# A change to a kernel

A Trainium2 kernel in raw Bass. Each change is traced through the code before it is run; then its result is given, and at the end why.

## The inputs

From the reference program:

~~~python
D_MODEL = 1024
BATCH = 1
SEQ = 256
DEPTH = 1
N_META = 16
EPS = 1e-6
N_BRANCH = 4
POOL_WINDOWS = (2, 4, 8, 16)
POOL_GROUP = 64
POOL_W = POOL_GROUP * 4
MLA_HEADS = 8
QK_NOPE = 64
QK_ROPE = 32
V_DIM = 64
Q_RANK = 256
KV_RANK = 128
ROPE_THETA = 10000.0
MLA_W = MLA_HEADS * V_DIM
Q_BLOCK = 128
CONF_W = 256
CONF_K = 31
SC_W = 256
SC_K = 3
IN_SPLITS = (POOL_W, POOL_W,
             Q_RANK, KV_RANK, QK_ROPE, MLA_W,
             2 * CONF_W, CONF_W,
             3 * SC_W, SC_W,
             N_BRANCH * D_MODEL)
IN_W = sum(IN_SPLITS)
DEPTH_2 = 2
N_MIXERS = 4
HEAD_DIM = 128
CHUNK = 64
GLA_HEADS = 4
GLA_DK = D_MODEL // 2 // GLA_HEADS
GLA_DV = D_MODEL // GLA_HEADS
GLA_GATE_RANK = 16
GLA_GATE_NORMALIZER = 16.0
GLA_COLS = (GLA_HEADS * GLA_DK, GLA_HEADS * GLA_DK, GLA_HEADS * GLA_DV, GLA_HEADS * GLA_DV, GLA_GATE_RANK)
MOBA_HEADS = D_MODEL // HEAD_DIM
MOBA_BLOCK = 256
MOBA_TOPK = 3
MOBA_QCHUNK = 16
MOBA_COLS = (D_MODEL, D_MODEL, D_MODEL)
def setup_inputs(seed=0):
    out = dict(first_inputs(seed))
    for name, value in second_inputs(seed + 1).items():
        if name != "x":
            out[name + "_2"] = value
    return out
def setup_inputs(seed=0):
    import zlib
    import numpy as np
    out = dict(_drawn_inputs(seed))
    spreads = {}
    factors = {'gate_bias': 8.0,
     'q_norm_g': 8.0,
     'kv_norm_g': 7.212,
     'conf_dw_b': 4.417,
     'conf_ln_g': 9.215,
     'conf_ln_b': 20.518,
     'gla_b_gk_2': 8.0,
     'gla_norm_g_2': 26.012,
     'pool_scale': 6.572}
    for name, (base, spread) in spreads.items():
        noise = np.random.default_rng([zlib.crc32(name.encode()), seed]).standard_normal(out[name].shape)
        drawn = base * np.exp(spread * noise) if base else spread * noise
        out[name] = __import__('jax').numpy.asarray(drawn.astype(out[name].dtype))
    for name, factor in factors.items():
        out[name] = (out[name] * factor).astype(out[name].dtype)
    return out
~~~

## The kernel

This version passes the check below. Parts that the changes do not touch are left out, as marked.

~~~python
from contextlib import ExitStack
import numpy as np
import concourse.bass as bass
import concourse.mybir as mybir
F32 = mybir.dt.float32
F32R = mybir.dt.float32r
I32 = mybir.dt.int32
ALU = mybir.AluOpType
ACT = mybir.ActivationFunctionType
AX = mybir.AxisListType
P = 128
ROWS, META, DM = 256, 16, 1024
KEYS = ROWS + META
TILES, KC = ROWS // P, DM // P
EPS, LN_EPS = 1e-6, 1e-5
ALPHA = (2.0 * 2) ** 0.25
SLOT, RING, LEAD = 1024, 4, 3
HEADS, NOPE, ROPE, VD = 8, 64, 32, 64
QK = NOPE + ROPE
CONF_K, SC_K = 31, 3
GLA_H, DK, DV, CH = 4, 128, 256, 64
NCH = ROWS // CH
FFN = 2816
FCH = FFN // P
# ... lines 25 to 37 left out
FIRST, COUNT, TOTAL = {}, {}, 0
for _name, _n in STAGES:
    FIRST[_name], COUNT[_name] = TOTAL, _n
    TOTAL += _n
OUTS = ["z%d" % _i for _i in range(13)]
OUTS += ["gate_sc%d" % _i for _i in range(4)]
for _u, _b in (("sc", "pool"), ("pool", "conf")):
    for _i in (0, 2):
# ... lines 46 to 54 left out
OUT = {_n: _i for _i, _n in enumerate(OUTS)}
MISC = ["vec"] + ["x0_%d" % _i for _i in range(KC)] + ["ssq_kv", "ssq_cq"]
MISC += ["uq%d" % _i for _i in range(4)] + ["kn%d" % _i for _i in range(8)] + ["vt%d" % _i for _i in range(3)]
MISC += ["pool", "krs", "krc"] + ["qs%d" % _i for _i in range(4)] + ["conf_mean", "conf_var"]
for _h in range(HEADS + 2):
    MISC += (["s%d" % _h] if _h < HEADS else []) + (["pt%d" % (_h - 2), "pm%d" % (_h - 2)] if _h >= 2 else [])
MISC += ["x1_%d" % _i for _i in range(4)] + ["la0", "la1", "sg0", "sg1", "ke0", "ke1"]
# ... lines 62 to 72 stand in the diff
            ("gla_b_gk_2", 4)]
VEC, VEC_N = {}, 0
for _name, _n in VEC_ROWS:
    VEC[_name] = VEC_N
    VEC_N += _n
S0, S1 = META + P, META + ROWS
CONST = {}
CONST_N = 0
for _name, _n in [("ident", P), ("ones", P), ("mask_mla", S0 + S1), ("mask_moba", P + ROWS), ("cos", KEYS),
                  ("sin", KEYS), ("swap", ROPE), ("inv_freq", 1), ("sign", 1)]:
    CONST[_name] = CONST_N
    CONST_N += _n
def constants():
# ... lines 86 to 103 left out
    swap = np.roll(np.eye(ROPE, dtype=np.float32), ROPE // 2, axis=1)
    put("swap", slice(0, ROPE), swap)
    put("swap", rope, swap)
    inv2 = np.power(np.float32(500000.0), -np.arange(0, 32, 2, dtype=np.float32) / np.float32(32)).astype(np.float32)
# ... lines 108 to 113 stand in the diff
    def number(self, ahead=0):
        return self.at + ahead if self.loop is None else self.loop * self.body + (self.at + ahead)
    def ring(self, ahead=0):
        return (self.at + ahead) % RING
# ... lines 118 to 120 left out
def over_slots(eng, first, count, loops=None, body=RING):
    groups = count // body if loops is None else loops
    done = 0
    if groups >= 2:
# ... lines 125 to 127 left out
        done = body * groups
    for j in range(done, count):
        yield Slot(first + j, j, None)
def hybrid_stack(nc, d, out):
    with ExitStack() as ctx:
        cursor = [(nc.sbuf_base + 63) // 64 * 64]
        def place(name, cols, dt=F32):
            cols = [cols] if isinstance(cols, int) else list(cols)
            t = nc.alloc_sbuf_tensor_at(name, [P] + cols, dt, offset=cursor[0])
            cursor[0] += (int(np.prod(cols)) * 4 + 31) // 32 * 32
            return t
        staged = place("staged", [RING, SLOT])
        w_hi = place("w_hi", [RING, SLOT], F32R)
        w_lo = place("w_lo", [RING, SLOT], F32R)
# ... lines 142 to 150 left out
        trig = place("trig", [2, ROWS])
        w_gk = place("w_gk", GLA_H * DK)
        head_gain = place("head_gain", DV)
        ssq = place("ssq", 8)
        rs = place("rs", [3, 8])
# ... lines 156 to 158 left out
        neg_max = place("neg_max", [2, 2])
        sums = place("sums", [2, 2])
# ... lines 161 to 208 left out
        scores = place("scores", [2, S0 + S1])
        probs = place("probs", [2, S0 + S1])
# ... lines 211 to 237 left out
        gg = place("gg", [TILES, GLA_H * DV])
# ... lines 239 to 246 left out
        h_hi = place("h_hi", [FCH, ROWS], F32R)
        h_lo = place("h_lo", [FCH, ROWS], F32R)
# ... lines 249 to 254 left out
        mq = place("mq", [HEADS, ROWS])
        mk = place("mk", [HEADS, ROWS])
        mv = place("mv", [TILES, DM])
        mscores = place("mscores", [2, P + ROWS])
# ... lines 259 to 264 stand in the diff
        flat_gates = gates[:].rearrange("p c r -> p (c r)")
        m_rows, meta_h = flat_gates[0:META, 0:DM], flat_gates[0:META, DM:2 * DM]
        pos_i = kr_t[0:ROPE, 0:ROWS].bitcast(I32)
# ... lines 268 to 270 left out
        acc = ctx.enter_context(nc.psum_tensor("acc", [P, 2, 2, 512], F32))
        misc = ctx.enter_context(nc.psum_tensor("misc", [P, 4, 512], F32))
        def sem(name):
            return ctx.enter_context(nc.semaphore(name))
        landed = [sem("landed%d" % i) for i in range(RING)]
        rounded, split, weights_used = sem("rounded"), sem("split"), sem("weights_used")
        evacuated = [sem("evacuated%d" % i) for i in range(2)]
        bank_full = [sem("bank_full%d" % i) for i in range(4)]
        bank_read = [sem("bank_read%d" % i) for i in range(4)]
        dve_chain, act_chain, pool_chain = sem("dve_chain"), sem("act_chain"), sem("pool_chain")
# ... lines 281 to 287 stand in the diff
            "m_probs", "m_ready", "m_rounded", "m_split", "max_ready", "meta_cleared",
            "mk_roped", "mla_loaded", "mo_rounded", "mq_roped", "norm_loaded", "normed",
# ... lines 290 to 296 left out
        def cst(name, n, rows=slice(0, P)):
            return const[rows, CONST[name]:CONST[name] + n]
        ident, ones = cst("ident", P), cst("ones", P)
        def pair(name):
            return OUT[name] % 2
        def await_out(eng, name):
            eng.wait_ge(evacuated[OUT[name] % 2], OUT[name] // 2 + 1)
        def bank(name):
            return misc[:, BANK[name] % 4, :]
        def await_full(eng, name):
            eng.wait_ge(bank_full[BANK[name] % 4], BANK[name] // 4 + 1)
        def await_read(eng, name):
            eng.wait_ge(bank_read[BANK[name] % 4], BANK[name] // 4 + 1)
        def read_sem(name):
            return bank_read[BANK[name] % 4]
        def slot_done(eng, stage, index):
            eng.wait_ge(weights_used, FIRST[stage] + index + 1)
# ... lines 314 to 408 left out
        def _(pe):
# ... lines 410 to 415 left out
            def exact(dst, st_hi, st_lo, mv_hi, mv_lo, start, stop):
                pe.matmul(dst, st_hi, mv_hi, start=start, stop=False)
                pe.matmul(dst, st_hi, mv_lo, start=False, stop=False)
                return pe.matmul(dst, st_lo, mv_hi, start=False, stop=stop)
# ... lines 420 to 431 left out
            def t_stage(first, count, out0, mv_hi, mv_lo, halves=2, body=RING):
                for sl in over_slots(pe, first, count, body=body):
                    o = out0 + sl.index // 2
                    if sl.index % 2 == 0:
                        if sl.loop is not None:
                            pe.wait_ge(evacuated[o % 2], sl.loop * (body // 4) + o // 2)
                        elif o >= 2:
                            pe.wait_ge(evacuated[o % 2], o // 2)
                    t_slot(sl, o % 2, sl.index % 2, mv_hi, mv_lo, halves=halves,
                           first=sl.index % 2 == 0, last=sl.index % 2 == 1)
# ... lines 442 to 485 left out
                        mm.then_inc(s["tile0_done"], 1)
            def open_bank(name):
                u = BANK[name]
                if u >= 4:
                    pe.wait_ge(bank_read[u % 4], u // 4)
                return misc[:, u % 4, :]
            def filled(ins, name):
                ins.then_inc(bank_full[BANK[name] % 4], 1)
# ... lines 494 to 707 left out
            for hd in range(GLA_H):
                for half, chunks in (("a", (0, 1)), ("b", (2,))):
                    b = open_bank("upd%d%s" % (hd, half))
                    for n in chunks:
                        mm = pe.matmul(b[:, n % 2 * DV:n % 2 * DV + DV], ke_half[:, n % 2, hd * TILES + n // 2, :],
# ... lines 713 to 717 left out
            for hd in range(GLA_H - 2, GLA_H):
                await_read(pe, "upd%da" % hd)
                await_read(pe, "upd%db" % hd)
            for j in range(4):
                b = open_bank("o%d" % j)
                t = j // 2
                for i in range(2):
                    hd = j % 2 * 2 + i
                    dst = b[:, i * DV:(i + 1) * DV]
                    rows = slice(t * P, t * P + P)
                    pe.matmul(dst, intra[:, hd * TILES + t, :], gv[:, t, hd * DV:(hd + 1) * DV], start=True, stop=False)
                    if t == 1:
                        pe.matmul(dst, qd_half[:, 0, hd, rows], state[:, hd, 1, :], start=False, stop=False)
                    mm = pe.matmul(dst, qd_half[:, 1, hd, rows], state[:, hd, 2 * t, :], start=False, stop=True)
# ... lines 732 to 739 stand in the diff
                            tr = pe.transpose(b[:, c * ROWS + t * P:c * ROWS + t * P + P],
                                              gg[:, t, (2 * j + c) * P:(2 * j + c) * P + P], ident)
                    filled(tr, "ot%d" % j)
# ... lines 743 to 749 stand in the diff
            def swiglu(layer):
                tag = "gu%d" % layer
                t_first(FIRST[tag], tag + "_0", "x2" if layer == 0 else "x4", 2 + 4 * layer)
# ... lines 753 to 766 stand in the diff
                    ready(Slot(FIRST[tag] + k, k, None))
                for n in names:
                    open_out(n)
# ... lines 770 to 799 stand in the diff
                filled(pe.matmul(b[:, P:P + ROWS], mq[:, i, P:ROWS], mk[:, i, :], start=True, stop=True), "ms%d" % i)
            def moba_turn(i):
                pe.wait_ge(s["m_probs"], i + 1)
                b = open_bank("mt%d" % i)
                for c in range(3):
                    tr = pe.transpose(b[:, c * P:(c + 1) * P], mprobs[:, i % 2, c * P:(c + 1) * P], ident)
                filled(tr, "mt%d" % i)
            pe.wait_ge(s["mq_roped"], 4)
# ... lines 808 to 823 stand in the diff
                await_read(pe, "mt%d" % i)
                dst = acc[:, pair(name), i % 2, :]
                cols = slice(i * HD, (i + 1) * HD)
# ... lines 827 to 829 left out
            n_product("moba_out", mo_hi, mo_lo, lambda q: await_out(pe, "moba_heads%d" % q))
            swiglu(1)
        @block.scalar
        def _(act):
            chained = [0]
            def link(ins):
                chained[0] += 1
                ins.then_inc(act_chain, 1)
                act.wait_ge(act_chain, chained[0])
# ... lines 839 to 847 left out
            def copy_out(dst, src, name, func=ACT.Copy, **kw):
                nc.scalar.activation(dst, src, func, **kw).then_inc(evacuated[OUT[name] % 2], 1)
# ... lines 850 to 931 left out
            for before, b in (("sc", "pool"), ("pool", "conf")):
                for h in range(2):
                    lead(Slot(FIRST["y_%s%d" % (before, h)], 0, None))
                    stage = "gate_%s%d" % (b, h)
                    for sl in over_slots(act, FIRST[stage], 4, loops=0):
# ... lines 937 to 943 left out
                        if stage == "gate_conf0" and sl.index == 2:
                            act.wait_ge(s["conf_zn"], 1)
                            nc.scalar.activation(conf_sq[:, 0, :], conv[:, 0, :], ACT.Sigmoid, bias=col("conf_ln_b", 0))
                            nc.scalar.activation(conf_sq[:, 1, :], conv[:, 1, :], ACT.Sigmoid,
                                                 bias=col("conf_ln_b", 1)).then_inc(s["conf_sig"], 1)
# ... lines 949 to 951 left out
            def mla_probsT(i):
                await_full(act, "pt%d" % i)
                nc.scalar.copy(probsT[:, i % 2, :], bank("pt%d" % i)[:, 0:3 * P]).then_inc(read_sem("pt%d" % i), 1)
                await_full(act, "pm%d" % i)
                nc.scalar.copy(metaT[0:META, i % 2, :], bank("pm%d" % i)[0:META, 0:ROWS]).then_inc(read_sem("pm%d" % i), 1)
            def mla_u_hi(i):
                await_out(act, "heads%d" % i)
                nc.scalar.copy(u_mla_hi[:, i, :], u_mla[:, i, :]).then_inc(s["u_mla_rounded"], 1)
            act.wait_ge(s["meta_cleared"], 1)
# ... lines 961 to 975 stand in the diff
                    b, name = g // 2, "gate_mla%d" % (g // 2)
                    slot_done(act, "gate_mla%d" % (g // 4), g % 4)
                    await_out(act, "y_conf%d" % b)
                    func = ACT.Identity if b < 3 else ACT.Sigmoid
# ... lines 980 to 985 stand in the diff
            mla_u_hi(3)
# ... lines 987 to 991 left out
            def squares(t, hf):
                k = 2 * t + hf
                return nc.scalar.activation(junk[:, k * 512:(k + 1) * 512], acc[:, pair("w_o%d" % hf), t, :], ACT.Square,
                                            accum_out=ssq[:, k:k + 1])
# ... lines 996 to 1003 left out
                    act.wait_ge(s["tile0_done"], TAILS["w_o"])
# ... lines 1005 to 1062 left out
            for sl in over_slots(act, FIRST["gla_g"], 8, loops=0):
# ... lines 1064 to 1076 left out
                if sl.index == 4:
                    junk1 = e_inv[:].rearrange("p h r -> p (h r)")
                    junk2 = e_end[:].rearrange("p h r -> p (h r)")
                    for j in range(4):
                        await_full(act, "o%d" % j)
                        for i in range(2):
                            k = 2 * j + i
                            dst = (junk1 if k < 4 else junk2)[:, k % 4 * DV:(k % 4 + 1) * DV]
                            nc.scalar.activation(dst, bank("o%d" % j)[:, i * DV:(i + 1) * DV], ACT.Square,
                                                 accum_out=ssq[:, k:k + 1]).then_inc(s["o_ssq"], 1)
                if sl.index == 7:
                    round_gated(0)
# ... lines 1089 to 1098 stand in the diff
                for sl in over_slots(act, FIRST[tag], COUNT[tag]):
                    lead(sl)
                    og = OUT[tag + "_0"]
                    if sl.index == 1:
                        act.wait_ge(weights_used, sl.number(1))
                        nc.scalar.activation(h_gate[:], acc[:, og % 2, :, 0:ROWS], ACT.Silu).then_inc(evacuated[og % 2], 1)
                    if sl.index == 3:
                        act.wait_ge(evacuated[(og + 1) % 2], sl.loop + ((og + 1) // 2 + 1))
                        nc.scalar.copy(h_hi[:, bass.ds(sl.loop * 2, 2), :], hidden[:]).then_inc(s["h_rounded"], 1)
# ... lines 1108 to 1150 left out
        def _(dve):
# ... lines 1152 to 1156 left out
            def link(ins):
                dve.wait_ge(dve_chain, count(ins))
# ... lines 1159 to 1270 left out
            def conv_taps(lo, hi):
                for j in range(lo, hi):
                    k = CONF_K - 1 - j
                    for c in range(2):
                        w = col("conf_dw_w", 2 * k + c)
                        if j == 0:
                            ins = nc.vector.tensor_scalar(conv[:, c, :], glu[:, c, META:KEYS], w, col("conf_dw_b", c),
                                                          ALU.mult, ALU.add)
                        else:
                            r0 = max(0, j - META)
                            dve.wait_ge(dve_chain, conv_last[c])
                            ins = nc.vector.scalar_tensor_tensor(conv[:, c, r0:], glu[:, c, META + r0 - j:KEYS - j], w,
                                                                 conv[:, c, r0:], ALU.mult, ALU.add)
                        if j == CONF_K - 1 and c == 1:
                            dve.wait_ge(dve_chain, conv_last[0])
                            ins.then_inc(s["conv_done"], 1)
                        else:
                            conv_last[c] = count(ins)
# ... lines 1289 to 1307 left out
            def two_heads(a):
                return a.unsqueeze(1).to_broadcast([ROPE, 2, ROWS])
# ... lines 1310 to 1318 left out
            def rotate(t, q, name, sin, cos):
                await_full(dve, name)
                read(nc.vector.tensor_tensor(t, bank(name)[q.start_partition():q.start_partition() + ROPE, :]
                                             .rearrange("p (h r) -> p h r", h=2), two_heads(sin), ALU.mult), name)
                link(nc.vector.tensor_tensor(q, q, two_heads(cos), ALU.mult))
                await_read(dve, name)
                return nc.vector.tensor_tensor(q, q, t, ALU.add)
            def rotate_queries(pairs):
                dve.wait_ge(s["kr_roped"], 1)
                for j in pairs:
                    t = rope_t[rope, :].rearrange("p (h r) -> p h r", h=2)
                    rotate(t, qT[rope, 2 * j:2 * j + 2, :], "qs%d" % j, cst("sin", KEYS, rope)[:, META:],
                           cst("cos", KEYS, rope)[:, META:]).then_inc(s["q_roped"], 1)
                    dve.wait_ge(s["q_roped"], j + 1)
            for sl in over_slots(dve, 0, COUNT["z"], loops=0):
                lead(sl)
                if sl.at == 1:
                    trig_reduce()
                if sl.at == 6:
# ... lines 1338 to 1345 stand in the diff
                    await_full(dve, "pool")
                    await_out(dve, "z9")
                    for c in range(2):
                        last = nc.vector.scalar_tensor_tensor(pool_gate[:, c, :], bank("pool")[:, c * ROWS:(c + 1) * ROWS],
# ... lines 1350 to 1368 left out
            def conf_centre():
                await_full(dve, "conf_mean")
                for c in range(2):
                    last = nc.vector.scalar_tensor_tensor(conv[:, c, :], bank("conf_mean")[:, 0:ROWS], -1.0 / (2 * P),
                                                          conv[:, c, :], ALU.mult, ALU.add)
                read(last, "conf_mean")
            def conf_norm():
# ... lines 1376 to 1380 left out
                for c in range(2):
                    last = nc.vector.scalar_tensor_tensor(conv[:, c, :], conv[:, c, :], col("conf_ln_g", c), r, ALU.mult, ALU.mult)
                last.then_inc(s["conf_zn"], 1)
            def conf_operand():
                dve.wait_ge(s["conf_sig"], 1)
                for c in range(2):
                    last = nc.vector.scalar_tensor_tensor(conv[:, c, :], conv[:, c, :], col("conf_ln_b", c), conf_sq[:, c, :],
# ... lines 1388 to 1397 left out
            for sl in over_slots(dve, FIRST["gate_sc"], 8, loops=0):
                lead(sl)
                if sl.index == 0:
# ... lines 1401 to 1408 stand in the diff
                    lead(Slot(FIRST["y_%s%d" % (before, h)], 0, None))
# ... lines 1410 to 1417 stand in the diff
                            conf_norm()
# ... lines 1419 to 1423 left out
            def masked_max(i, name, n0, sc, scale, mask, done):
# ... lines 1425 to 1427 left out
                await_read(dve, name)
                nc.vector.tensor_reduce(neg_max[:, i % 2, 0:1], sc[:, 0:n0], AX.X, ALU.max, negate=True)
                nc.vector.tensor_reduce(neg_max[:, i % 2, 1:2], sc[:, n0:], AX.X, ALU.max, negate=True).then_inc(done, 1)
            def normalise(i, pr, n0, exp_done, done):
                dve.wait_ge(exp_done, i + 1)
                link(nc.vector.reciprocal(inv_sum[:, i % 2, :], sums[:, i % 2, :]))
                nc.vector.tensor_scalar(pr[:, 0:n0], pr[:, 0:n0], inv_sum[:, i % 2, 0:1], None, ALU.mult)
                nc.vector.tensor_scalar(pr[:, n0:], pr[:, n0:], inv_sum[:, i % 2, 1:2], None, ALU.mult).then_inc(done, 1)
            def mla_norm(i):
                normalise(i, probs[:, i % 2, :], S0, s["exp_done"], s["probs_ready"])
            def mla_gated(i):
                dve.wait_ge(s["heads_done"], 2 * i + 2)
                taken(nc.vector.tensor_tensor(u_mla[:, i, :], acc[:, pair("heads%d" % i), 0, 0:ROWS], mla_gate[:, i, :],
                                              ALU.mult), "heads%d" % i)
            def mla_rest(i):
# ... lines 1443 to 1450 stand in the diff
                    take_out("conf", n // 5)
                if n < HEADS:
# ... lines 1453 to 1459 stand in the diff
            mla_rest(3)
            dve.wait_ge(s["m_added"], 8)
            dve.wait_ge(s["mla_gates"], 3)
            for i in range(5):
                if i < 4:
                    slot_done(dve, "y_mla", i)
                    gate_out("mla", i)
                    await_out(dve, "y_mla%d" % i)
                    nc.vector.tensor_tensor(halves(m, i), halves(m, i), y_gated[:, (gated[0] - 1) % 2],
                                            ALU.add).then_inc(s["m_ready"], 1)
# ... lines 1470 to 1476 left out
            for t in range(TILES):
# ... lines 1478 to 1482 left out
                for hf in range(2):
                    cols = slice(hf * 512, hf * 512 + 512)
                    name = "w_o%d" % hf
                    ins = nc.vector.scalar_tensor_tensor(y[:, t, cols], acc[:, pair(name), t, :], r, gain[:, cols],
# ... lines 1487 to 1502 left out
            def residuals(t, parts):
                for name, hf in parts:
                    cols = slice(hf * 512, hf * 512 + 512)
                    ins = nc.vector.scalar_tensor_tensor(y[:, t, cols], x[:, t, cols], ALPHA, acc[:, pair(name), t, :],
                                                         ALU.mult, ALU.add)
                    if t == TILES - 1:
                        taken(ins, name)
                    else:
                        n = count(ins)
                for name, hf in parts:
                    if t == TILES - 1:
                        await_out(dve, name)
                    else:
                        dve.wait_ge(dve_chain, n)
                    last = nc.vector.bn_stats(stats[:, t, hf, :], y[:, t, hf * 512:hf * 512 + 512])
                link(last)
# ... lines 1519 to 1538 left out
            for sl in over_slots(dve, FIRST["gla_k"], 4, loops=0):
                lead(sl)
                if sl.index == 0:
                    for j in range(2):
                        dve.wait_ge(s["la_abs"], j + 1)
                        for i in range(2):
                            c = 2 * j + i
                            last = nc.vector.tensor_scalar(la[:, c, :], bank("la%d" % j)[:, i * ROWS:(i + 1) * ROWS],
# ... lines 1547 to 1554 left out
                    nc.vector.tensor_tensor_scan(la_e[:].rearrange(flat), reset[:].rearrange(flat), la[:].rearrange(flat), 0.0,
                                                 ALU.mult, ALU.add).then_inc(s["cum_ready"], 1)
                    dve.wait_ge(s["cum_ready"], 1)
                    chunks = la_e[:].rearrange("p h (n i) -> p (h n) i", i=CH)
                    nc.vector.tensor_tensor(la[:].rearrange("p h (n i) -> p (h n) i", i=CH),
                                            chunks[:, :, CH - 1:CH].to_broadcast([P, GLA_H * NCH, CH]), chunks,
                                            ALU.subtract).then_inc(s["end_ready"], 1)
            for sl in over_slots(dve, FIRST["gla_v"], 8, loops=0):
                lead(sl)
                if sl.index == 0:
                    await_out(dve, "gla_q0")
                    await_out(dve, "gla_q1")
                    dve.wait_ge(s["e_ready"], 3)
                    nc.vector.tensor_tensor(qd[:], gq[:], e_cum[:], ALU.mult).then_inc(s["qd_ready"], 1)
                if sl.index == 1:
                    await_out(dve, "gla_k0")
                    await_out(dve, "gla_k1")
# ... lines 1572 to 1580 stand in the diff
                    dve.wait_ge(s["o_rounded"], j + 1)
                    read(rest(halves(o_lo, j), bank("ot%d" % j).rearrange("p (c r) -> p c r", c=2), halves(o_hi, j)), "ot%d" % j)
            for sl in over_slots(dve, FIRST["gla_g"], 8, loops=0):
                lead(sl)
                if sl.index == 2:
                    for hd in range(GLA_H):
                        a, b = "upd%da" % hd, "upd%db" % hd
                        await_full(dve, a)
                        nc.vector.tensor_copy(state[:, hd, 0, :], bank(a)[:, 0:DV]).then_inc(s["state_ready"], 1)
                        dve.wait_ge(s["state_ready"], hd + 1)
# ... lines 1591 to 1594 left out
                        await_read(dve, a)
                        read(nc.vector.scalar_tensor_tensor(state[:, hd, 2, :], state[:, hd, 1, :],
                                                            e_cum[:, hd, 3 * CH - 1:3 * CH], bank(b)[:, 0:DV],
                                                            ALU.mult, ALU.add), b)
                if sl.index == 4:
# ... lines 1600 to 1619 stand in the diff
                    rest_gated(1)
                    lent = 3
# ... lines 1622 to 1629 left out
                dve.wait_ge(s["tile0_done"], TAILS[stage])
# ... lines 1631 to 1636 left out
            def swiglu(layer):
                tag = "gu%d" % layer
                og = OUT[tag + "_0"]
                for sl in over_slots(dve, FIRST[tag], COUNT[tag]):
                    lead(sl)
                    if sl.index == 3:
                        dve.wait_ge(weights_used, sl.number(1))
# ... lines 1644 to 1646 left out
                        dve.wait_ge(s["h_rounded"], sl.loop + (layer * (FCH // 2) + 1))
                        rest(h_lo[:, bass.ds(sl.loop * 2, 2), :], hidden[:],
                             h_hi[:, bass.ds(sl.loop * 2, 2), :]).then_inc(s["h_split"], 1)
# ... lines 1650 to 1660 stand in the diff
            swiglu(0)
# ... lines 1662 to 1672 stand in the diff
            dve.wait_ge(s["trig_ready"], 1)
# ... lines 1674 to 1686 stand in the diff
                lead(Slot(FIRST["moba_v"] + i, i, None))
            moba_norm(HEADS - 1)
# ... lines 1689 to 1696 left out
        def _(pool):
            chained = [0]
            def link(ins):
                chained[0] += 1
                ins.then_inc(pool_chain, 1)
                pool.wait_ge(pool_chain, chained[0])
# ... lines 1703 to 1707 left out
            src, reach = pool_v, 1
# ... lines 1709 to 1723 left out
            nc.gpsimd.tensor_tensor(glu[:], glu[:], glu_g[:], ALU.mult).then_inc(s["glu_ready"], 1)
# ... lines 1725 to 1767 left out
            for c in range(2):
                view = "p h (t c i) -> p (h t) c i"
                nc.gpsimd.tensor_copy(qd_half[:, c].rearrange(view, t=TILES, c=2)[:, :, c, :],
                                      qd[:].rearrange(view, t=TILES, c=2)[:, :, c, :]).then_inc(s["half_ready"], 1)
            await_read(pool, "sg0")
            await_read(pool, "sg1")
            pool.wait_ge(s["half_ready"], 2)
            for c in range(2):
                if c == 1:
                    pool.wait_ge(s["intra_ready"], 1)
# ... lines 1778 to 1784 stand in the diff
                    cols = slice(hf * 512, hf * 512 + 512)
                    pool.wait_ge(s["scaled0"], 2 * k + hf + 1)
                    nc.gpsimd.tensor_tensor(x[:, 0, cols], y[:, 0, cols], shift[:, cols], ALU.add).then_inc(s["x_ready0"], 1)
            for k, stage in enumerate(("gu0", "moba_q", "gu1")):
                lend(FIRST[stage], 1)
# ... lines 1790 to 1795 stand in the diff
          "w_out_sc", "w_o", "post_norm_g", "positions_2", "gla_w_in_2", "gla_w_gk_2", "gla_b_gk_2", "gla_norm_g_2",
          "gla_w_out_2", "moba_w_in_2", "moba_w_out_2", "ffn_w_gu_2", "ffn_w_down_2", "ln_g_2", "ln_b_2"]
# ... lines 1798 to 1809 left out
~~~

## The check

Each version is built for the chip and then run in the instruction-level simulator with its race detector on. The run must end, and the outputs must be finite and agree with the reference within bounds. A version can fail by a data race, a semaphore race, a deadlock, NaN or inf, wrong values, a read of memory that it has not written, or a refusal by the build. The simulator fills memory that was never written with NaN and refuses most reads of bytes that still belong to an earlier tile.

## Change 1, to the kernel above

~~~diff
--- before.py
+++ after.py
@@ -62,11 +62,11 @@
 for _h in range(GLA_H):
     MISC += ["upd%da" % _h, "upd%db" % _h]
 MISC += ["o%d" % _i for _i in range(4)] + ["ot%d" % _i for _i in range(4)] + ["x2_%d" % _i for _i in range(4)]
-MISC += ["x3_%d" % _i for _i in range(4)] + ["rq%d" % _i for _i in range(4)] + ["rk%d" % _i for _i in range(4)]
+MISC += ["x3_%d" % _i for _i in range(4)]
 for _h in range(HEADS + 2):
     MISC += (["ms%d" % _h] if _h < HEADS else []) + (["mt%d" % (_h - 2)] if _h >= 2 else [])
 MISC += ["x4_%d" % _i for _i in range(4)]
-TAILS = {_n: _i + 1 for _i, _n in enumerate(["w_o", "gla_out", "down0", "moba_out", "down1"])}
+TAILS = {_n: _i + 1 for _i, _n in enumerate(["w_o", "gla_out", "moba_out"])}
 BANK = {_n: _i for _i, _n in enumerate(MISC)}
 VEC_ROWS = [("pre_norm_g", 8), ("gate_bias", 32), ("pool_scale", 2), ("q_norm_g", 2), ("kv_norm_g", 1),
             ("conf_dw_w", 2 * CONF_K), ("conf_dw_b", 2), ("conf_ln_g", 2), ("conf_ln_b", 2), ("sc_dw_w", 2 * SC_K),
@@ -108,6 +108,8 @@
     put("inv_freq", slice(0, 32), np.concatenate([inv2, inv2])[:, None])
     put("sign", slice(0, 32), np.concatenate([-np.ones(16), np.ones(16)]).astype(np.float32)[:, None])
     return c
+Z_TAPS = {10 + _i: (2 * _i, 2 * _i + 2) for _i in range(7)}
+Z_TAPS.update({17: (14, 15), 18: (15, 16), 20: (16, 17), 21: (17, 18), 23: (18, 19), 25: (19, 21)})
 class Slot:
     def __init__(self, at, index, loop, body=RING):
         self.at, self.index, self.loop, self.body = at, index, loop, body
@@ -259,6 +261,8 @@
         mprobs = place("mprobs", [2, P + ROWS])
         mprobsT = place("mprobsT", [HEADS, P + ROWS])
         mrope = place("mrope", 2 * ROWS)
+        mq_swap = place("mq_swap", [HEADS, ROWS])
+        mk_swap = place("mk_swap", [HEADS, ROWS])
         end4 = cursor[0]
         assert max(end1, end2, ffn_end, end4) <= nc.sbuf_usable_end, (end1, end2, ffn_end, end4, nc.sbuf_usable_end)
         scratch = y[:].rearrange("p t c -> p (t c)")
@@ -281,7 +285,7 @@
         s = {n: sem(n) for n in (
             "cleared", "conf_rounded", "conf_sig", "conf_split", "conf_squared", "conf_u",
             "conf_zn", "const_loaded", "conv_done", "cum_ready", "e_ready",
-            "end_ready", "exp_done", "gain_loaded", "o_gated", "gk_loaded", "glu_ready",
+            "end_ready", "exp_done", "gain_loaded", "o_gated", "gg0_ready", "gg1_ready", "swapped_q", "swapped_k", "down_part","gk_loaded", "glu_ready",
             "h_rounded", "h_split", "half_ready", "heads_done", "intra_ready", "k_spread", "tile0_done", "wo_ssq",
             "ke_ready", "ki_ready", "kr_roped", "kv_normed", "la_abs", "la_log",
             "m_added", "mla_gates", "y_first", "m_exp", "m_heads_done", "m_max",
@@ -732,8 +736,12 @@
                 filled(mm, "o%d" % j)
             n_slots("gla_g", ["gla_g0", "gla_g1"], xt_hi, xt_lo, 4, 7)
             def turn_gated(hf):
-                pe.wait_ge(s["o_gated"], hf + 1)
                 for j in (2 * hf, 2 * hf + 1):
+                    if hf == 0:
+                        await_read(pe, "o0")
+                        await_read(pe, "o2")
+                    else:
+                        pe.wait_ge(s["o_gated"], j - 1)
                     b = open_bank("ot%d" % j)
                     for c in range(2):
                         for t in range(TILES):
@@ -743,7 +751,7 @@
             turn_gated(0)
             n_slots("gla_g", ["gla_g0", "gla_g1"], xt_hi, xt_lo, 7, 8)
             def gated_ready(q):
-                if q == 2:
+                if q == 1:
                     turn_gated(1)
                 await_read(pe, "ot%d" % q)
             n_product("gla_out", o_hi, o_lo, gated_ready)
@@ -753,14 +761,11 @@
                 t_stage(FIRST[tag] + 2, COUNT[tag] - 2, OUT[tag + "_1"], xt_hi, xt_lo, body=2 * RING)
                 tag = "down%d" % layer
                 names = [tag + "_0", tag + "_1"]
-                def down_tile(k, t):
+                def down_half(k, t, hf):
                     sl = Slot(FIRST[tag] + k, k, None)
-                    rows = slice(t * P, t * P + P)
-                    for hf in range(2):
-                        cols = slice(hf * 512, hf * 512 + 512)
-                        mm = exact(acc[:, pair(names[hf]), t, :], h_hi[:, k, rows], h_lo[:, k, rows],
-                                   w_hi[:, sl.ring(), cols], w_lo[:, sl.ring(), cols], start=k == 0, stop=k == FCH - 1)
-                    return mm
+                    rows, cols = slice(t * P, t * P + P), slice(hf * 512, hf * 512 + 512)
+                    return exact(acc[:, pair(names[hf]), t, :], h_hi[:, k, rows], h_lo[:, k, rows],
+                                 w_hi[:, sl.ring(), cols], w_lo[:, sl.ring(), cols], start=k == 0, stop=k == FCH - 1)
                 def down_ready(k):
                     if k % 2 == 0:
                         pe.wait_ge(s["h_split"], layer * FCH // 2 + k // 2 + 1)
@@ -770,30 +775,23 @@
                 for k in range(FCH - RING):
                     down_ready(k)
                     for t in range(TILES):
-                        mm = down_tile(k, t)
+                        for hf in range(2):
+                            mm = down_half(k, t, hf)
                     mm.then_inc(weights_used, 1)
                 for t in range(TILES):
-                    for k in range(FCH - RING, FCH):
-                        if t == 0:
-                            down_ready(k)
-                        mm = down_tile(k, t)
-                        if t == 1:
-                            mm.then_inc(weights_used, 1)
-                    if t == 0:
-                        mm.then_inc(s["tile0_done"], 1)
+                    for hf in range(2):
+                        for k in range(FCH - RING, FCH):
+                            if t == 0 and hf == 0:
+                                down_ready(k)
+                            mm = down_half(k, t, hf)
+                            if t == 1 and hf == 1:
+                                mm.then_inc(weights_used, 1)
+                        if t == 0 or hf == 0:
+                            mm.then_inc(s["down_part"], 1)
             swiglu(0)
             t_first(FIRST["moba_q"], "moba_q0", "x3", 4)
             t_stage(FIRST["moba_q"] + 2, 6, OUT["moba_q1"], xt_hi, xt_lo)
-            r32 = slice(0, ROPE)
-            def swap_halves(tag, src, o, pairs):
-                for j in pairs:
-                    await_out(pe, "%s%d" % (o, j))
-                    filled(pe.matmul(open_bank("%s%d" % (tag, j))[r32, :], cst("swap", ROPE, r32),
-                                     src[r32, 2 * j:2 * j + 2, :], start=True, stop=True), "%s%d" % (tag, j))
-            t_stage(FIRST["moba_k"], 4, OUT["moba_k0"], xt_hi, xt_lo)
-            swap_halves("rq", mq, "moba_q", range(4))
-            t_stage(FIRST["moba_k"] + 4, 4, OUT["moba_k2"], xt_hi, xt_lo)
-            swap_halves("rk", mk, "moba_k", range(2))
+            t_stage(FIRST["moba_k"], 8, OUT["moba_k0"], xt_hi, xt_lo)
             def moba_scores(i):
                 b = open_bank("ms%d" % i)
                 pe.matmul(b[:, 0:P], mq[:, i, 0:P], mk[:, i, 0:P], start=True, stop=True)
@@ -808,16 +806,16 @@
             for i in range(HEADS + 2):
                 if i < HEADS:
                     n_slots("moba_v", ["moba_v0", "moba_v1"], xt_hi, xt_lo, i, i + 1)
-                    if i == 0:
-                        swap_halves("rk", mk, "moba_k", range(2, 4))
                     if i % 2 == 0:
                         pe.wait_ge(s["mk_roped"], i // 2 + 1)
                     moba_scores(i)
-                if i >= 2:
+                if 2 <= i < HEADS + 1:
                     moba_turn(i - 2)
             await_out(pe, "moba_v0")
             await_out(pe, "moba_v1")
             for i in range(HEADS):
+                if i == HEADS // 2:
+                    moba_turn(HEADS - 1)
                 name = "moba_heads%d" % (i // 2)
                 if i % 2 == 0:
                     open_out(name)
@@ -961,15 +959,9 @@
             for n in range(HEADS + 2):
                 g = n - 1 - n // 5
                 lead(Slot(FIRST["y_conf0"] + n, n, None))
-                if n >= 2:
-                    mla_probsT(n - 2)
-                if n < HEADS:
-                    act.wait_ge(s["max_ready"], n + 1)
-                    nc.scalar.activation(probs[:, n % 2, 0:S0], scores[:, n % 2, 0:S0], ACT.Exp, bias=neg_max[:, n % 2, 0:1],
-                                         accum_out=sums[:, n % 2, 0:1])
-                    nc.scalar.activation(probs[:, n % 2, S0:], scores[:, n % 2, S0:], ACT.Exp, bias=neg_max[:, n % 2, 1:2],
-                                         accum_out=sums[:, n % 2, 1:2]).then_inc(s["exp_done"], 1)
                 if n == HEADS:
+                    for b in (1, 2):
+                        await_out(act, "gate_mla%d" % b)
                     for b in range(3):
                         nc.scalar.activation(halves(gates, b), halves(gates, b), ACT.Sigmoid).then_inc(s["mla_gates"], 1)
                 if n % 5 and g % 2 == 1:
@@ -980,6 +972,14 @@
                     nc.scalar.activation(gates[:, 2 * b, :], acc[:, pair(name), 0, 0:ROWS], func, bias=gate_bias("mla", 2 * b))
                     copy_out(gates[:, 2 * b + 1, :], acc[:, pair(name), 1, 0:ROWS], name, func,
                              bias=gate_bias("mla", 2 * b + 1))
+                if n >= 2:
+                    mla_probsT(n - 2)
+                if n < HEADS:
+                    act.wait_ge(s["max_ready"], n + 1)
+                    nc.scalar.activation(probs[:, n % 2, 0:S0], scores[:, n % 2, 0:S0], ACT.Exp, bias=neg_max[:, n % 2, 0:1],
+                                         accum_out=sums[:, n % 2, 0:1])
+                    nc.scalar.activation(probs[:, n % 2, S0:], scores[:, n % 2, S0:], ACT.Exp, bias=neg_max[:, n % 2, 1:2],
+                                         accum_out=sums[:, n % 2, 1:2]).then_inc(s["exp_done"], 1)
                 if n in (6, 8):
                     mla_u_hi((n - 6) // 2)
             mla_u_hi(2)
@@ -1089,10 +1089,14 @@
                 if sl.index % 4 == 3:
                     hf = sl.index // 4
                     slot_done(act, "gla_g", sl.index)
-                    copy_out(gg[:, :, hf * 512:(hf + 1) * 512], acc[:, pair("gla_g%d" % hf), :, :], "gla_g%d" % hf, ACT.Silu)
+                    if hf == 0:
+                        copy_out(gg[:, :, 0:512], acc[:, pair("gla_g0"), :, :], "gla_g0", ACT.Silu)
+                    else:
+                        nc.scalar.activation(gg[:, :, 512:768], acc[:, pair("gla_g1"), :, 0:256], ACT.Silu).then_inc(s["gg1_ready"], 1)
+                        copy_out(gg[:, :, 768:1024], acc[:, pair("gla_g1"), :, 256:512], "gla_g1", ACT.Silu)
             for sl in over_slots(act, FIRST["gla_out"], 8, loops=0):
                 lead(sl)
-                if sl.index == 2:
+                if sl.index == 1:
                     round_gated(1)
             def swiglu(layer):
                 tag = "gu%d" % layer
@@ -1338,8 +1342,7 @@
                     kvq_norm()
                 if sl.at == 10:
                     dve.wait_ge(s["glu_ready"], 1)
-                if 10 <= sl.at < 17:
-                    conv_taps(2 * (sl.at - 10), 2 * (sl.at - 10) + 2)
+                conv_taps(*Z_TAPS.get(sl.at, (0, 0)))
                 if sl.at == 19:
                     short_conv()
                 if sl.at == 22:
@@ -1401,8 +1404,8 @@
                     dve.wait_ge(s["pool_rounded"], 1)
                     rest(u_pool_lo[:], pool_gate[:], u_pool_hi[:]).then_inc(s["pool_split"], 1)
                     rotate_queries(range(2, 4))
-                else:
-                    conv_taps(14 + 2 * (sl.index - 1), 16 + 2 * (sl.index - 1))
+                elif sl.index <= 5:
+                    conv_taps(19 + 2 * sl.index, 21 + 2 * sl.index)
             for before, b in (("sc", "pool"), ("pool", "conf")):
                 for h in range(2):
                     take_out(before, h)
@@ -1410,8 +1413,6 @@
                     stage = "gate_%s%d" % (b, h)
                     for sl in over_slots(dve, FIRST[stage], 4, loops=0):
                         lead(sl)
-                        if stage == "gate_pool0" and sl.index < 2:
-                            conv_taps(28 + 2 * sl.index, min(CONF_K, 30 + 2 * sl.index))
                         if stage == "gate_pool1" and sl.index == 0:
                             conf_centre()
                         if stage == "gate_conf0" and sl.index == 0:
@@ -1443,8 +1444,8 @@
                 dve.wait_ge(s["u_mla_rounded"], i + 1)
                 rest(u_mla_lo[:, i, :], u_mla[:, i, :], u_mla_hi[:, i, :]).then_inc(s["u_mla_split"], 1)
             for n in range(HEADS + 2):
-                if n == 5:
-                    mla_gated(0)
+                if n in (5, 7, 9):
+                    mla_gated((n - 5) // 2)
                 if 1 <= n <= HEADS:
                     mla_norm(n - 1)
                 if n % 5 == 0:
@@ -1453,7 +1454,6 @@
                     masked_max(n, "s%d" % n, S0, scores[:, n % 2, :], float(QK) ** -0.5, "mask_mla", s["max_ready"])
                 lead(Slot(FIRST["y_conf0"] + n, n, None))
                 if n in (7, 9):
-                    mla_gated((n - 5) // 2)
                     mla_rest((n - 7) // 2)
             mla_gated(3)
             mla_rest(2)
@@ -1572,9 +1572,12 @@
                     nc.vector.tensor_tensor(ki[:], gk[:], e_inv[:], ALU.mult).then_inc(s["ki_ready"], 1)
                 if sl.index == 2:
                     nc.vector.tensor_tensor(ke[:], gk[:], e_end[:], ALU.mult).then_inc(s["ke_ready"], 1)
-            def gate_heads(hf):
-                await_out(dve, "gla_g%d" % hf)
-                cols = slice(hf * 512, hf * 512 + 512)
+            def gate_head(hd):
+                if hd == 2:
+                    dve.wait_ge(s["gg1_ready"], 1)
+                else:
+                    await_out(dve, "gla_g1")
+                cols = slice(hd * DV, (hd + 1) * DV)
                 nc.vector.tensor_tensor(gg[:, :, cols], gg[:, :, cols], y[:, :, cols], ALU.mult).then_inc(s["o_gated"], 1)
             def rest_gated(hf):
                 for j in (2 * hf, 2 * hf + 1):
@@ -1600,20 +1603,21 @@
                     dve.wait_ge(s["o_ssq"], 8)
                     link(mean_eps(rs[:, 0, :], ssq[:], DV, EPS))
                     link(newton(rs[:, 0, :], rs[:, 1, :], rs[:, 2, :]))
-                    for j in range(4):
+                    dve.wait_ge(s["gg0_ready"], 1)
+                    for j in (0, 2, 1, 3):
                         for i in range(2):
                             hd = j % 2 * 2 + i
-                            last = nc.vector.scalar_tensor_tensor(y[:, j // 2, hd * DV:(hd + 1) * DV],
-                                                                  bank("o%d" % j)[:, i * DV:(i + 1) * DV],
-                                                                  rs[:, 1, 2 * j + i:2 * j + i + 1], head_gain[:], ALU.mult, ALU.mult)
+                            cols = slice(hd * DV, (hd + 1) * DV)
+                            dst, by = (gg, gg[:, j // 2, cols]) if hd < 2 else (y, head_gain[:])
+                            last = nc.vector.scalar_tensor_tensor(dst[:, j // 2, cols], bank("o%d" % j)[:, i * DV:(i + 1) * DV],
+                                                                  rs[:, 1, 2 * j + i:2 * j + i + 1], by, ALU.mult, ALU.mult)
                         read(last, "o%d" % j)
-                if sl.index == 6:
-                    for j in range(4):
-                        await_read(dve, "o%d" % j)
-                    gate_heads(0)
                 if sl.index == 7:
                     rest_gated(0)
-            gate_heads(1)
+            for j in (1, 3):
+                await_read(dve, "o%d" % j)
+            gate_head(2)
+            gate_head(3)
             def out_stage(stage, k):
                 lent = 0
                 if stage == "gla_out":
@@ -1650,11 +1654,13 @@
                 stage = "down%d" % layer
                 for sl in over_slots(dve, FIRST[stage], COUNT[stage] - 3, loops=4):
                     lead(sl)
-                dve.wait_ge(s["tile0_done"], TAILS[stage])
                 for t in range(TILES):
-                    if t == 1:
-                        slot_done(dve, stage, COUNT[stage] - 1)
-                    residuals(t, [("%s_%d" % (stage, hf), hf) for hf in range(2)])
+                    for hf in range(2):
+                        if t == 0 or hf == 0:
+                            dve.wait_ge(s["down_part"], 3 * layer + 2 * t + hf + 1)
+                        else:
+                            slot_done(dve, stage, COUNT[stage] - 1)
+                        residuals(t, [("%s_%d" % (stage, hf), hf)])
                     norm_tile(2 * layer + 1, t)
             rest_rows("x2")
             handed_back("gu0")
@@ -1662,11 +1668,14 @@
             rest_rows("x3")
             handed_back("moba_q")
             r32 = slice(0, ROPE)
-            def moba_rotate(tag, src, done, pairs):
+            def moba_rotate(src, swap, swapped, done, pairs):
                 t = mrope[r32, :].rearrange("p (h r) -> p h r", h=2)
                 for j in pairs:
-                    ins = rotate(t, src[r32, 2 * j:2 * j + 2, :], "%s%d" % (tag, j), trig[r32, 1, :], trig[r32, 0, :])
-                    ins.then_inc(done, 1)
+                    hs = slice(2 * j, 2 * j + 2)
+                    dve.wait_ge(swapped, 32 * (j // 2 + 1))
+                    nc.vector.tensor_tensor(t, swap[r32, hs, :], two_heads(trig[r32, 1, :]), ALU.mult)
+                    link(nc.vector.tensor_tensor(src[r32, hs, :], src[r32, hs, :], two_heads(trig[r32, 0, :]), ALU.mult))
+                    nc.vector.tensor_tensor(src[r32, hs, :], src[r32, hs, :], t, ALU.add).then_inc(done, 1)
                     dve.wait_ge(done, j + 1)
             for sl in over_slots(dve, FIRST["moba_q"], 8):
                 lead(sl)
@@ -1674,13 +1683,13 @@
             for sl in over_slots(dve, FIRST["moba_k"], 8, loops=0):
                 lead(sl)
                 if sl.index == 4:
-                    moba_rotate("rq", mq, s["mq_roped"], range(4))
-            moba_rotate("rk", mk, s["mk_roped"], range(2))
+                    moba_rotate(mq, mq_swap, s["swapped_q"], s["mq_roped"], range(4))
+            moba_rotate(mk, mk_swap, s["swapped_k"], s["mk_roped"], range(2))
             def moba_norm(i):
                 normalise(i, mprobs[:, i % 2, :], P, s["m_exp"], s["m_probs"])
             for i in range(HEADS):
                 if i == 0:
-                    moba_rotate("rk", mk, s["mk_roped"], range(2, 4))
+                    moba_rotate(mk, mk_swap, s["swapped_k"], s["mk_roped"], range(2, 4))
                 if i >= 1:
                     moba_norm(i - 1)
                 masked_max(i, "ms%d" % i, P, mscores[:, i % 2, :], float(HD) ** -0.5, "mask_moba", s["m_max"])
@@ -1778,7 +1787,13 @@
                 blk = intra[c * CH:c * CH + CH, :, c * CH:c * CH + CH]
                 nc.gpsimd.affine_select(out=blk, in_=blk, pattern=[[0, GLA_H * TILES], [1, CH]], compare_op=ALU.is_ge, fill=0.0,
                                         base=0, channel_multiplier=-1).then_inc(s["intra_ready"], 1)
+            pool.wait_ge(s["gk_loaded"], 32)
             pool.wait_ge(s["intra_ready"], 2)
+            await_out(pool, "gla_g0")
+            for t in range(TILES):
+                g = gg[:, t, 0:512].rearrange("p (h e) -> p h e", h=2)
+                last = nc.gpsimd.tensor_tensor(g, g, head_gain[:].unsqueeze(1).to_broadcast([P, 2, DV]), ALU.mult)
+            last.then_inc(s["gg0_ready"], 1)
             lend(FIRST["gla_out"] + LEAD, 3)
             def norm_tile0(k):
                 for hf in range(2):
@@ -1790,6 +1805,15 @@
                 norm_tile0(k)
                 lend(FIRST[stage] + 1, LEAD - 1)
                 load_norm(k + 1)
+                if stage == "moba_q":
+                    half = ROPE // 2
+                    for name, src, swap, swapped in (("moba_q", mq, mq_swap, s["swapped_q"]), ("moba_k", mk, mk_swap, s["swapped_k"])):
+                        for j in range(2):
+                            hs = slice(4 * j, 4 * j + 4)
+                            await_out(pool, "%s%d" % (name, 2 * j))
+                            await_out(pool, "%s%d" % (name, 2 * j + 1))
+                            pool.dma_start(swap[0:half, hs, :], src[half:ROPE, hs, :]).then_inc(swapped, 16)
+                            pool.dma_start(swap[half:ROPE, hs, :], src[0:half, hs, :]).then_inc(swapped, 16)
             norm_tile0(3)
 _NAMES = ["x", "meta_tokens", "pre_norm_g", "w_in", "gate_bias", "pool_w", "pool_scale", "w_out_pool", "q_norm_g", "w_uq",
           "kv_norm_g", "w_ukv", "w_out_mla", "conf_dw_w", "conf_dw_b", "conf_ln_g", "conf_ln_b", "w_out_conf", "sc_dw_w",
~~~

### Trace

1. Hunks in order.
   - `MISC` loses `rq*`/`rk*`; `TAILS` loses the down stages.
   - `Z_TAPS` is a new tap schedule.
   - `mq_swap` and `mk_swap` are placed, 8*256*4 = 8192 bytes per partition each.
   - New semaphores: `gg0_ready`, `gg1_ready`, `swapped_q`, `swapped_k`, `down_part`.
   - PE `turn_gated` gets new waits, and its second call moves to q == 1.
   - PE down tail: order becomes tile, half, k.
   - PE `swap_halves` is removed; `moba_turn(7)` moves into the heads loop.
   - ACT MLA loop: gate evacuation comes before `mla_probsT` and the exponentials, with two waits added.
   - ACT `gla_g1` is copied in two parts; `round_gated(1)` runs at index 1.
   - DVE: taps, `mla_gated` position, `gate_head`, gated product into `gg`, residuals per half, and `moba_rotate` from the swap buffers.
   - Pool: `gg` times `head_gain`, then eight DMAs in all for the swaps.

2. Bank numbering. Removing eight names shifts `ms*`, `mt*` and `x4_*` down by 8, which keeps their values mod 4. `BANK // 4` falls by two, matching the eight removed fills and reads. `open_bank` and `await_read` both derive from `BANK`, so the counts stay consistent.

3. Convolution taps. Slots 10 to 16 give taps 0..13. Slots 17, 18, 20, 21, 23 give 14, 15, 16, 17, 18, and slot 25 gives 19, 20. In gate_sc, index 1 gives `conv_taps(21, 23)`, index 3 gives 25, 26, and index 5 gives 29, 30. All 31 taps appear once and in order. `conv_taps(0, 0)` is empty. The last tap still signals `conv_done`.

4. Down tail. `down_part` rises after (0,0), (0,1) and (1,0), three per layer. DVE waits `3 * layer + 2 * t + hf + 1`: 1, 2, 3 for layer 0 and 4, 5, 6 for layer 1. The part (1,1) uses `slot_done`. Each (pair, t) of `acc` is its own 2 KiB bank, so DVE reading (0,0) while PE fills (0,1) touches different banks. `weights_used` rises only at t == 1, hf == 1, for k = 18..21, the last reader of each ring slot. `taken` fires at t == 1 for each half, after that half's t = 0 read on the same queue. The numbers agree.

5. Gated product. ACT writes `gg` columns 0..511 and signals through `evacuated`. Pool does `await_out(pool, "gla_g0")`, waits for `head_gain` by `gk_loaded` at 32, multiplies both tiles and signals `gg0_ready`. DVE waits for it, then for j = 0 and 2 multiplies the bank by rs and by `gg` into `gg`. Only one tensor operand is in PSUM, and Pool touches only SBUF.
   PE's `await_read` of o0 and o2 covers heads 0, 1 in both tiles, exactly what ot0 and ot1 read. For ot1, `open_bank` also waits for o1, which DVE reads later in the same block without needing ot0.

6. Second half. `gg1_ready` covers columns 512..767; the `gla_g1` evacuation covers 768..1023. `gate_head(2)` makes `o_gated` 1, and `gate_head(3)` makes it 2. PE waits `j - 1`: 1 for ot2 and 2 for ot3. The columns (2j + c)*128 are 512..767 and 768..1023, the right heads. Can `round_gated(1)` at index 1 block PE? PE turns at q == 1, behind only early slots of `gla_out`. The body of `lead` is left out, so the ring position cannot be traced exactly; nothing printed closes a cycle.

7. MLA order. Gates are evacuated by ACT at n = 2, 4, 7, 9. The wait is for gate slot g, while `mla_probsT(n - 2)` now comes afterwards. A hang would need PE to want that transpose copy before its slot n; PE's MLA loop is left out. At n == 8, waits on gate_mla1 and gate_mla2 refer to ACT evacuations at n = 4 and 7, already issued. `mla_gated(1)` at 7 has the same relative place as `mla_gated(0)` at 5.

8. Final MoBA turn. PE now awaits `moba_v0` and `moba_v1` before `moba_turn(7)`, and computes heads 0..3 first. If ACT evacuated `moba_v` only after copying mt7, there would be a cycle. The ACT lines are left out, so this remains a risk and not a finding.

9. Swap data. Rows 16..31 go to 0..15 and back, for four heads, equal to the symmetric roll by 16 of the constant `swap`. Pool waits for both evacuations of each group. DVE overwrites `mq` only after its wait on the swap, intended to protect the DMA's read as well. Values are as before if each wait really means its own DMAs.

10. Does it? For `moba_q`, j = 0 issues two DMAs, each `.then_inc(swapped, 16)`. Then Pool waits only for `moba_q2` and `moba_q3`, and issues two more on the same `swapped_q`. No wait on `swapped_q` stands on Pool between the groups.
    DVE reaches `dve.wait_ge(swapped, 32 * (j // 2 + 1))` at moba_k index 4, after all the q outputs may be available. For pairs 0 and 1 the threshold is 32, for 2 and 3 it is 64, while four DMAs worth 64 may be in flight.

11. The Trainium skill's DMA page says that a DMA's increment is made of separate completions of up to 16 engines, that completion is not FIFO per issuing engine, and that two DMAs in flight sharing one semaphore can fill each other's count. With 15 from each of the first two and 2 from the later ones, 32 is reached while the first group is incomplete. DVE may then read `mq_swap` heads 0..3 before they land, or overwrite `mq` under a DMA's read. The threshold 64 is safe because it is the full total. `swapped_k` has the same form: the second group waits only on evacuations, not on DVE's wait for 32.

12. Weighing. Space grows by 16 KiB in the fourth region, whose total cannot be formed here. The clearest fault is the intermediate threshold 32 on a semaphore fed by both DMA groups, a wait that different increments can meet. The possible hang of step 8 ranks below it because its deciding lines are unseen. The forecast is a semaphore race at `swapped_q`, with some doubt whether the detector treats one Pool queue as ordered.

Verdict before the run: it fails with a semaphore race (chance of passing: 34 in 100).

### Result

The version failed with a semaphore race.

~~~text
SemaphoreRace: DVE (I-7816) waits for semaphore $137 swapped_q >= 32, which can be met by Pool (I-8378) (incremented it to 16), Pool (I-8379) (incremented it to 32) and also by Pool (I-8382) (incremented it to 48), Pool (I-8383) (incremented it to 64): on hardware the wait may pass after either.
~~~

## Trying a fix

Steps 10 and 11 found this fault. DVE (I-7816) wants `swapped_q` >= 32 from Pool I-8378 and I-8379, but I-8382 and I-8383 carry the same semaphore to 64 unordered. The second group must follow the first one's completion; one wait in the shared loop also mends `swapped_k`.

~~~diff
--- before.py
+++ after.py
@@ -1813,4 +1813,6 @@
                             await_out(pool, "%s%d" % (name, 2 * j))
                             await_out(pool, "%s%d" % (name, 2 * j + 1))
+                            if j == 1:
+                                pool.wait_ge(swapped, 32)
                             pool.dma_start(swap[0:half, hs, :], src[half:ROPE, hs, :]).then_inc(swapped, 16)
                             pool.dma_start(swap[half:ROPE, hs, :], src[0:half, hs, :]).then_inc(swapped, 16)
~~~

Pool's wait for 32 can be met only by the first two DMAs, as the later two stand behind it. DVE's wait for 32 is then safe because the uncounted increments follow the counted ones; 64 remains the full total. No semaphore or space is added, and Pool waits only on DMAs it has already issued, so no cycle is closed. What remains is a fault that this message hid, such as one around the late `moba_turn(HEADS - 1)`. Chance of passing: 83 in 100.

The patched version passed the check.

The run confirms that the shared semaphore was the fault and that no other fault shows in the check; the patched version was not run on a chip. The patch cures it with more order than the data needs: heads 4..7 are now copied only after heads 0..3 have landed, so that overlap is lost. A semaphore for each group, at the two `.then_inc(swapped, 16)` lines and DVE's wait, would keep it. No run tested the `swapped_k` half alone.

## Why change 1 failed

One rule stands behind the message and behind the warning in the Trainium skill's DMA page: a wait must not be satisfiable by increments other than those it stands for, unless these are ordered after it or after the ones it counts. Before the change the swap was a PE matmul into a bank of its own turn, and `await_full` counted fills that one engine made in order, so no DMA completion was involved.

A chip can be harmed: the page says two DMAs in flight sharing a semaphore can fill each other's count. DVE could read `mq_swap` rows before they land, or overwrite `mq` rows still being read. No chip was run.

The trace in hindsight. The forecast was right, and steps 10 and 11 decided it. Steps 7 and 8 rested on left-out PE and ACT lines, and step 6 on the unseen body of `lead`. Those lines stand unchanged in the patched version, so its pass shows no hang in the ACT reorder, `moba_turn(7)` or `round_gated(1)` in the simulator. The space total left open in step 12 also fits there. The twin form on `swapped_k` named in step 11 is closed in the patched version by the same wait, which stands in the loop over both names. The doubt in step 12 about one Pool queue is settled for this wait: the detector does not take it to order the two groups' increments of `swapped_q`.

To carry over. When a change replaces compute by several DMAs that share one semaphore, check every wait below the full total: unless the later DMAs are held back until that wait has passed or the earlier ones have landed, raise it to the full total or give each group its own semaphore, even on one queue.
